# A change to a kernel

A Trainium2 kernel in raw Bass. Each change is traced through the code before it is run; then its result is given, and at the end why.

## The inputs

From the reference program:

~~~python
D_MODEL = 1024
BATCH = 1
SEQ = 512
DEPTH = 2
N_EVEN = (DEPTH + 1) // 2
N_ODD = DEPTH // 2
NSA_HEADS = 8
HEAD_DIM = 64
KV_GROUPS = 2
HEADS_PER_GROUP = NSA_HEADS // KV_GROUPS
N_BRANCH = 3
CMP_BLOCK = 32
CMP_STRIDE = 16
CMP_HIDDEN = 128
SEL_BLOCK = 64
SEL_TOPK = 8
WINDOW = 512
Q_BLOCK = 128
FORCE_BONUS = 1e4
NEG = -1e30
POOL_WIDTH = D_MODEL // 2
POOL_WINDOWS = (2, 4, 8, 16)
POOL_GROUPS = len(POOL_WINDOWS)
POOL_GROUP_DIM = POOL_WIDTH // POOL_GROUPS
NSA_WIDTH = NSA_HEADS * HEAD_DIM
KV_WIDTH = KV_GROUPS * HEAD_DIM
GATE_WIDTH = NSA_HEADS * N_BRANCH
IN_WIDTH = NSA_WIDTH + N_BRANCH * 2 * KV_WIDTH + GATE_WIDTH + POOL_WIDTH
MIX_WIDTH = NSA_WIDTH + POOL_WIDTH
CONV_WIDTH = 31
FFN_HIDDEN = -(-8 * D_MODEL // (3 * 256)) * 256
DEPTH_2 = 1
GLA_HEADS = 4
GLA_DK = 64
GLA_DV = 128
GLA_QK_DIM = GLA_HEADS * GLA_DK
GLA_V_DIM = GLA_HEADS * GLA_DV
GATE_RANK = 16
GATE_NORMALIZER = 16.0
CHUNK = 64
CONV_DIM = 512
CONV_WIDTH_2 = 3
IN_DIM = sum(IN_SPLITS)
def setup_inputs(seed=0):
    out = dict(first_inputs(seed))
    for name, value in second_inputs(seed + 1).items():
        if name != "x":
            out[name + "_2"] = value
    return out
def setup_inputs(seed=0):
    import zlib
    import numpy as np
    out = dict(_drawn_inputs(seed))
    spreads = {}
    factors = {'cmp_pos_k': 8.0,
     'conv_b_pw1': 3.768,
     'conv_ln_b': 4.489,
     'conv_b_pw2': 2.701,
     'b_gate_2': 3.8,
     'gn_g_2': 3.755,
     'ln3_g_2': 27.76}
    for name, (base, spread) in spreads.items():
        noise = np.random.default_rng([zlib.crc32(name.encode()), seed]).standard_normal(out[name].shape)
        drawn = base * np.exp(spread * noise) if base else spread * noise
        out[name] = __import__('jax').numpy.asarray(drawn.astype(out[name].dtype))
    for name, factor in factors.items():
        out[name] = (out[name] * factor).astype(out[name].dtype)
    return out
~~~

## The kernel

This version passes the check below. Parts that the changes do not touch are left out, as marked.

~~~python
from contextlib import ExitStack
import concourse.bass as bass
from concourse import mybir
F32 = mybir.dt.float32
F32R = mybir.dt.float32r
ALU = mybir.AluOpType
ACT = mybir.ActivationFunctionType
AXX = mybir.AxisListType.X
P = 128
S = 512
TB = S // P
# ... lines 12 to 17 stand in the diff
FH = 2816
KF = FH // P
PARTS = (range(0, 12), range(12, KF))
HALF = S // 2
Q4 = KD // 2
# ... lines 23 to 27 left out
NS = P // STRIP
# ... lines 29 to 74 left out
        self.eng, self.sem, self.base, self.j = eng, sem, 0, 0
# ... lines 76 to 80 left out
        self.before = self.base + self.j
# ... lines 82 to 87 left out
def program(nc, t):
    ctx = ExitStack()
    with ctx:
        def sb(name, shape, dt=F32):
            return ctx.enter_context(nc.sbuf_tensor(name, shape, dt))
        sems = {}
        def sem(name):
            if name not in sems:
# ... lines 96 to 118 stand in the diff
        def region(parts, then=()):
            got = []
            with ExitStack() as r:
                for name, shape, dt in parts:
                    got.append(r.enter_context(nc.sbuf_tensor(name, shape, dt)))
                for shared in then:
                    got += region(shared)
            return got
        (q_hi, q_lo, k_hi, k_lo, vf, v_tm, g_tm, vbd, up, wsum, dist, slopes, biast, s_sb, pt, acc, mx, nmx, sm, rec,
         rg, cmx, csm, cmp, kbd, kbd_hi, kbd_lo, ghid, w2c, cvalid, pinv, pt_odd,
         ) = region([
# ... lines 130 to 146 left out
        def probs(p, g, qb):
# ... lines 148 to 150 left out
            return {3: sq[:, g], 2: vf[:, g, 0:w], 0: vf[:, g, 384:S], 1: sqacc[:, g * 256:(g + 1) * 256]}[qb]
# ... lines 152 to 159 left out
        cbias = s_sb[:, 1, 0:TB * 256].rearrange("p (b c) -> p b c", b=TB)
        c2 = acc[:, 0:2, :]
        cmpf = acc[:, 2:4, :].rearrange("p b c -> p (b c)")[:, 0:16 * 62].rearrange("p (k n) -> p k n", k=16)
# ... lines 163 to 172 stand in the diff
        def combo(name):
            if name in SUMS:
                return bt_hi[:, SUMS.index(name)], bt_lo[:, SUMS.index(name)]
            rows, cols = {"B11": (0, 0), "B21": (1, 0), "T4": (0, 1), "B22": (1, 1)}[name]
            return tuple(v[:, rows * Q4:(rows + 1) * Q4, cols * HALF:(cols + 1) * HALF] for v in (act_hi, act_lo))
# ... lines 178 to 183 left out
        def up_banks(dn, u):
            return (ps[5], ps[7], ps[6]) if u % 2 == 0 else tuple(bank(T0[dn] + c) for c in (1, 2, 3))
        z, zc, mean, zsum, z4, diag, z0_hi, minus = region([
            ("z", [P, 2, CPAD + S], F32), ("zc", [P, KD, S], F32), ("mean", [P, S], F32), ("zsum", [P, S], F32),
            ("z4", [P, 2, NS, S + PELAST - NS], F32), ("diag", [P, 2, NS * (PELAST // NS), STRIP], F32),
            ("z0_hi", [P, S], F32R), ("minus", [P, P], F32R),
        ])
        (q2, k2, v2f, v2, gs, cbt, ccx, at, glr, wgu, la, la2, scan1, bc, qkd, glm, kdt, qe) = region([
# ... lines 192 to 203 left out
        pf_hi, pf_lo = region([("pf_hi", [P, 2, S], F32R), ("pf_lo", [P, 2, S], F32R)])
        ps = [ctx.enter_context(nc.psum_tensor(f"ps{i}", [P, S], F32)) for i in range(8)]
        silu = ps[4], ps[6]
        raw_full = [sem("raw_full0"), sem("raw_full1")]
        hi_done, split_done = sem("hi_done"), sem("split_done")
# ... lines 209 to 212 left out
        def shifted(b, i, width):
            src = z[i * STRIP:(i + 1) * STRIP, b, 0:width]
            return bass.AP(src.tensor, src.offset, [src.ap[0], [1, NS], src.ap[1]])
        @block.sync
        def _(sp):
            def load(n, slot, halves):
                if not (isinstance(n, int) and n < 2):
                    sp.wait_ge(split_done, n - 1)
                for dst, src in halves:
                    sp.dma_start(dst, src).then_inc(raw_full[slot], 16)
            def slot8(s):
                return raw[:, s].rearrange("p (k j c) -> p k j c", k=KD, j=2)
            def cols256(w, c0, s):
                v = w.rearrange("(k p) n -> p k n", p=P)
                r = raw[:, s].rearrange("p (k c) -> p k c", k=KD)
                return [(r[:, 0:4, :], v[:, 0:4, c0]), (r[:, 4:8, :], v[:, 4:8, c0])]
            def pair(w, c0, c1, s):
                v = w.rearrange("(k p) n -> p k n", p=P)
                r = slot8(s)
                return [(r[:, :, 0, :], v[:, :, c0]), (r[:, :, 1, :], v[:, :, c1])]
# ... lines 233 to 244 left out
            for half in range(2):
                sp.dma_start(*first_w[half]).then_inc(sem(f"w{half}_in"), 16)
                for c in (2 * half, 2 * half + 1):
# ... lines 248 to 252 left out
            def compress_w(name):
                w1 = t["cmp_k_w1" if name == "ck" else "cmp_v_w1"][0].rearrange("(k p) n -> p k n", p=P)
                straight(name, 1, lambda i, s: [
                    (raw[:, s].rearrange("p (k c) -> p k c", c=P)[:, a:a + 8], w1[:, a:a + 8]) for a in (0, 8)])
# ... lines 257 to 259 left out
            straight("gate", 1, lambda i, s: [
                (raw[:, s, 0:KD * STRIP].rearrange("p (k c) -> p k c", c=STRIP)[:, a:a + 4],
# ... lines 262 to 285 left out
            def stack(m):
                b, width = m % 2, S + petaps(m) - NS
                sp.wait_ge(sem("z_ready"), m + 1)
                sp.wait_ge(sem("conv_done"), m + 1)
                for i in range(NS if m < KD - 1 else NS // 2):
                    sp.dma_start(z4[:, b, i, 0:width], shifted(b, i, width)).then_inc(sem(f"z_stacked{b}"), 16)
# ... lines 292 to 315 left out
            def ple(i, s):
                r = raw[:, s, 0:1280].rearrange("p (k c) -> p k c", c=P)
# ... lines 318 to 325 left out
        def _(pool):
            pool.memset(ones[:, :], 1.0).then_inc(sem("ones_set"), 1)
# ... lines 328 to 338 left out
            def weight_sums(f, up_):
                for part, ks in zip("ab", PARTS):
                    for k in ks:
# ... lines 342 to 346 left out
                        r = raw[:, n % 2].rearrange("p (c t) -> p c t", c=4)
# ... lines 348 to 352 left out
                        pool.tensor_tensor(ssum[:, 0], r[:, 2], r[:, 0], ALU.subtract).then_inc(sem("w_sums"), 1)
# ... lines 354 to 356 left out
                        pool.tensor_tensor(ssum[:, 1], r[:, 3], ssum[:, 0], ALU.subtract).then_inc(sem("w_sums"), 1)
                        pool.wait_ge(sem("up_split"), 3 * u + 1)
                        pool.tensor_tensor(r[:, 1], r[:, 1], ssum[:, 0], ALU.subtract).then_inc(sem("w_sums"), 1)
                        pool.wait_ge(sem("w_sums"), 4 * u + 4)
            def biases_of(r):
                if r >= 2:
                    pool.wait_ge(sem("s_taken"), 3 * (2 * r - 2))
                for g in range(GR):
                    c = r + g * HPG
                    ins = pool.tensor_tensor(biases[r % 2][g], dist[:, :], slopes[:, c:c + 1].broadcast_to([P, S]),
# ... lines 367 to 370 left out
            for gi in range(4):
# ... lines 372 to 381 left out
                pool.tensor_tensor(up[:, gi, PPAD:], src[:, PPAD:], up[:, gi, PPAD:], ALU.subtract)\
# ... lines 383 to 395 left out
            def add_channels(i, m):
# ... lines 397 to 403 left out
                pool.tensor_tensor(sqacc[:, :], sqacc[:, :], sq[:, i % 2], ALU.add).then_inc(sem("sq_added"), 1)
            def diagonals(m):
                j = m % 2
# ... lines 407 to 413 stand in the diff
                parts = [(0, NS * PETAPS // NS, COL["strip_taps"] + m * PETAPS)]
                if m == KD - 1:
                    parts.append((PETAPS, PELAST - PETAPS, COL["strip_last"]))
                for first, count, c in parts:
                    ins = pool.tensor_tensor(diag[:, j, first:first + count], eye.broadcast_to([P, count, STRIP]),
                                             par[:, c:c + count].unsqueeze(2).broadcast_to([P, count, STRIP]), ALU.mult)
# ... lines 420 to 433 left out
            for k in range(OWN, KD):
                pool.tensor_tensor(zc[:, k:k + 1, :], zc[:, k:k + 1, :], mean[:, :].unsqueeze(1), ALU.subtract)\
# ... lines 436 to 445 left out
            def distance(lev):
# ... lines 447 to 452 left out
                ends = b3[:, :, last:last + 1].broadcast_to([P, 2 * S // (2 * m), 2 * m])
                pool.tensor_tensor(d3, *((b3, ends) if lev < len(LEVELS) else (ends, b3)), ALU.subtract)\
# ... lines 455 to 474 left out
        def _(act):
            seq = Chain(act, sem("act_seq"))
            def hi(n, i=0, cols=SLOT):
# ... lines 478 to 484 stand in the diff
                act.activation(sq[:, (k if kk is None else kk) % 2], src, ACT.Square).then_inc(sem("sq_ready"), 1)
            def cast(dst, src, name, scale=1.0):
                act.activation(dst, src, ACT.Copy, scale=scale).then_inc(sem(name), 1)
            def gain(q, k):
                return par[:, bass.ds(NORMS[q] + k, 1)]
            def root(q):
                act.wait_ge(sem("sumsq"), q + (0 if q > LN else 1))
                act.activation(rstd[:, :], ps[4][:, :], ACT.Sqrt, bias=(eps5 if q == LN else eps6)[:, :],
                               scale=1.0 / D).then_inc(sem("std_ready"), 1)
            def root_tokens(q):
                act.wait_ge(sem("sumsq"), q + (0 if q > LN else 1))
                act.activation(tok_rstd, ps[4][:, 0:TB], ACT.Sqrt, bias=(eps5 if q == LN else eps6)[:, :],
                               scale=1.0 / D).then_inc(sem("std_ready"), 1)
            act.wait_ge(sem("consts_set"), 1)
            act.activation(wtap[:, 0, 0:1], eps5[:, :], ACT.Copy)
            act.wait_ge(sem("gains_in"), 16)
# ... lines 501 to 507 stand in the diff
                    cast(act_hi[:, k], x[:, k], "xhi", gain(MIX, k))
            hi(N0["q"])
            for k in range(KD):
# ... lines 511 to 546 left out
            hi(N0["pool"], cols=4 * P)
            act.wait_ge(sem("cmp_pe"), 6)
            act.activation(acc[:, 1], ps[5][:, :], ACT.Copy).then_inc(sem("cmp_act"), 1)
            keys(1, "kvw")
            act.wait_ge(panel_done, N0["kvw"] + 1)
            for gi in range(4):
                act.wait_ge(sem("d_ready"), gi + 1)
                cast(act_hi[:, 4 + gi], up[:, gi, PPAD:], "d_hi")
            for r in (2, 3):
                act.wait_ge(sem("cmp_pe"), r + 5)
                act.activation(acc[:, r], ps[4 + r][:, :], ACT.Copy).then_inc(sem("cmp_act"), 1)
# ... lines 558 to 564 left out
            def copy_pt(p, g):
# ... lines 566 to 569 left out
                act.activation(pts[p % 2][g][:, 0:512], ps[4][:, :], ACT.Copy).then_inc(sem("pt_a"), 1)
                act.wait_ge(sem("pt_ready"), 3 * u + 3)
                act.activation(pts[p % 2][g][:, 1024:1280], ps[6][:, 0:256], ACT.Copy).then_inc(sem("pt_a"), 1)
            def pooled(gi):
                act.wait_ge(*((sem("pooled"), gi + 1) if gi < 3 else (panel_done, N0["pool"] + 1)))
                act.activation(y_f[gi], ps[4 + gi][:, :], ACT.Copy,
# ... lines 576 to 580 left out
            def cast_output(k):
                act.wait_ge(sem("o_added"), 2 * k + 2)
                cast(act_hi[:, k], acc[:, k], "o_hi")
            for p in range(pairs):
# ... lines 585 to 595 left out
                act.activation(factor, factor_bank(p)[:, :], ACT.Copy).then_inc(sem("r_copied"), 1)
                if p < 4:
                    act.wait_ge(bank_free, T0["pool"] + p + 5)
                    cast(act_hi[:, 4 + p], y_f[p], "y_hi")
                elif p < pairs - 1:
                    cast_output(p - 4)
            cast_output(3)
# ... lines 603 to 609 stand in the diff
                if w:
                    act.wait_ge(sem("up_product"), 6 * (w - 1) + (4, 6, 5)[c])
                src = ssum[:, c] if c < 2 else raw[:, n % 2, Q4 * P:2 * Q4 * P]
                act.activation(sw_hi[:, c], src, ACT.Copy)
# ... lines 614 to 617 left out
                act.activation(sum_bank(dn, c)[:, :], src, ACT.Copy).then_inc(sem("sum_hi"), 1)
            def take(u, dn, i):
# ... lines 620 to 624 left out
                dst = (a[:, 0:HALF], t2[:, u % 2, HALF:], t1[:, u % 2, HALF:])[i]
                act.activation(dst, (c, b, a)[i][:, 0:HALF], ACT.Copy).then_inc(sem("taken"), 1)
            def late(f, q, name, use, up_, ahead=0):
                for k in range(KD):
                    if k % 2 == 0 and k // 2 >= ahead:
                        hi(N0[name] + k // 2 + 1)
                    if k == KD - 1:
                        for kk in range(KD - 1):
                            act.wait_ge(sem("act_free"), 7 * use + kk + 1)
                            cast(act_hi[:, kk], x[:, kk], "xhi", gain(q, kk))
                    act.wait_ge(bank_free, T0[name] + k + 5)
                    if k == KD - 1:
                        act.wait_ge(panel_done, N0[name] + 4)
                        cast(act_hi[:, k], x[:, k], "xhi", gain(q, k))
# ... lines 639 to 641 left out
            def ffn(f, q, up, down, qn):
                for part, ks in zip("ab", PARTS):
                    up_, dn, cols = up + part, down + part, len(ks) * P
# ... lines 645 to 647 left out
                    def cast_hidden(u):
# ... lines 649 to 651 left out
                        cast(hid_hi[:, u - KF * f - ks[0]], t1[:, u % 2], "hidden_hi")
                    for k in ks:
                        u, n = KF * f + k, N0[up_] + k - ks[0]
                        first = k == ks[0]
                        if k == 0:
# ... lines 657 to 659 left out
                            cast(flat2(combo("T1")[0]), flat2(n1[:, :, :]), "bt_hi", -1.0)
                            continue
                        if k == 1:
# ... lines 663 to 665 left out
                            cast(flat2(combo("T2")[0]), flat2(tt2[:, :, :]), "bt_hi")
                            cast(flat2(combo("T3")[0]), flat2(tt3[:, :, :]), "bt_hi")
# ... lines 668 to 671 left out
                        if k == 2:
# ... lines 673 to 679 left out
                            cast(combo("T4")[0], tt4[:, :, :], "bt_hi")
# ... lines 681 to 692 left out
                        else:
                            hi(N0[dn], cols=cols)
# ... lines 695 to 729 left out
            for m in range(KD):
# ... lines 731 to 739 left out
                if m == KD - 1:
                    act.wait_ge(sem("ln_pe"), 1)
                    act.activation(mean[:, :], bank(T0["pw1"] + 12)[:, :], ACT.Copy).then_inc(sem("ln_act"), 1)
                    b, width = m % 2, S + petaps(m) - NS
                    act.wait_ge(sem("z_ready"), m + 1)
                    act.wait_ge(sem("conv_done"), m + 1)
                    for i in range(NS // 2, NS):
                        act.dma_start(z4[:, b, i, 0:width], shifted(b, i, width)).then_inc(sem(f"z_stacked{b}"), 16)
# ... lines 748 to 759 left out
            act.activation(tok_rstd, tok_rstd, ACT.Sqrt, bias=eps5[:, :]).then_inc(sem("std_ready"), 1)
            seq.link(act.activation(spare, eps5[:, :], ACT.Silu))
            act.wait_ge(sem("ln_pe"), 2 + 2)
            act.activation(mean[:, :], ps[4][:, :], ACT.Copy).then_inc(sem("ln_act"), 1)
            act.wait_ge(sem("ln_act"), 3)
            for k in range(KD):
# ... lines 766 to 771 left out
                cast(act_hi[:, k], silu[k % 2][:, :], "zhi")
# ... lines 773 to 775 left out
            act.wait_ge(sem("sumsq"), FINAL)
            act.activation(tok_first, ps[4][:, 0:TB], ACT.Sqrt, bias=eps6[:, :], scale=1.0 / D)\
                .then_inc(sem("std_ready"), 1)
            act.wait_ge(sem("second_sum"), 1)
            act.activation(tok_rstd, tok_sum, ACT.Sqrt, bias=eps6[:, :], scale=1.0 / D).then_inc(sem("std_ready"), 1)
# ... lines 781 to 798 left out
            def tap_products(k):
# ... lines 800 to 802 left out
                for tap, dst in enumerate((sq[:, 0], sq[:, 1], t3[:, 0])):
                    col = COL["conv_w_2"] + tap * 4 + k
                    act.activation(dst, ccx[:, k % 2, tap:tap + S], ACT.Copy, scale=par[:, col:col + 1])\
# ... lines 806 to 831 left out
            act.activation(head_rstd[:, :], ps[4][:, 0:GH * TB], ACT.Sqrt, bias=eps6[:, :], scale=1.0 / GDV)\
                .then_inc(sem("go_std"), 1)
            gate_tile(3)
            for k in range(4):
                cast(act_hi[:, 4 + k], cbt[:, k], "yc_hi")
            for h in range(GH):
                act.wait_ge(sem("go_out"), h + 1)
                cast(act_hi[:, h], t1[:, h % 2], "go_hi")
# ... lines 840 to 845 left out
            hi(N0["ple"] + 1, cols=10 * P)
            root(PLE)
            def ple(i, j, more):
                act.wait_ge(bank_free, 4 * i + (T0["ple"] + 2 * j + 5))
                act.activation(t3[:, j], t1[:, j], ACT.Sigmoid).then_inc(sem("ple_sig"), 1)
                if more:
                    hi(N0["ple"] + j + 2, i, cols=10 * P)
# ... lines 853 to 860 left out
        @block.tensor
        def _(pe):
            def mm3(out, lhs, rhs, start, stop):
# ... lines 864 to 872 stand in the diff
                if start:
                    pe.wait_ge(bank_free, i4 + (T + 1))
                for k in ks:
                    if act_wait:
# ... lines 877 to 880 left out
            def panel2(name, j, i=0, lhs=None, act_wait=None, after=None, ks=range(KD)):
                n, T = N0[name] + j, T0[name] + 2 * j
                pe.wait_ge(split_done, 2 * i + (n + 1))
                for c in range(2):
                    f = lhs(n, c) if lhs else (lambda k: slot(n, k, 256, c * P))
# ... lines 886 to 891 left out
            def first_panel(name, act_wait, mid=None):
# ... lines 893 to 895 left out
                for k in range(KD):
# ... lines 897 to 899 left out
                    for c in range(2):
                        ins = mm3(bank(T + c)[:, :], slot(n, k, 256, c * P), act_k(k), k == 0, k == KD - 1)
                        if k == KD - 1:
                            ins.then_inc(panel_done if c else tile_done, 1)
            def last_panel(name):
                n, T = N0[name] + 3, T0[name] + 6
                pe.wait_ge(split_done, n + 1)
                tile(T, 0, lambda k: slot(n, k), act_k, range(KD), tile_done)
                pe.wait_ge(bank_free, T + 2)
                for k in range(KD):
                    mm3(bank(T + 1)[:, :], slot(n, k, 256, P), act_k(k), k == 0, k == KD - 1)\
# ... lines 911 to 917 stand in the diff
                    ins = pe.matmul(ps[4][:, b:b + 1], sqacc[:, b * P:(b + 1) * P], ones[:, 0:1], start=True, stop=True)
                ins.then_inc(sem("sumsq"), 1)
            def repeat_rstd(count, src=tok_rstd, dst=5):
                pe.wait_ge(sem("tok_inv"), count)
                for b in range(TB):
                    ins = pe.matmul(ps[dst][:, b * P:(b + 1) * P], src[:, b:b + 1].broadcast_to([P, P]),
# ... lines 924 to 926 left out
            def halves(T, n, between):
                f = lambda k: slot(n, k)
# ... lines 929 to 931 left out
                tile(T + 1, 0, lambda k: slot(n, k, 256, P), act_k, range(KD), panel_done)
# ... lines 933 to 935 left out
            halves(T0["q"], N0["q"], lambda: sumsq(MIX))
            panel2("q", 1)
            def compress(j, name):
# ... lines 939 to 942 left out
                for k in range(16):
                    w_hi, w_lo = slot(n, k, P)
                    pe.matmul(bank(T)[:, 0:124], w_hi, cmp[:, k].rearrange("p j n -> p (j n)"), start=k == 0, stop=False)
                    ins = pe.matmul(bank(T)[:, 0:62], w_lo, cmp[:, k, 0], start=False, stop=k == 15)
# ... lines 947 to 1065 left out
            def repeat_factors(p):
# ... lines 1067 to 1069 left out
                for qb in range(TB):
                    for g in range(GR):
                        ins = pe.matmul(factor_bank(p)[g * DH:(g + 1) * DH, qb * P:(qb + 1) * P],
                                        rg[:, g, qb:qb + 1].broadcast_to([P, DH]), ident[:, :], start=True, stop=True)
                ins.then_inc(sem("r_ready"), 1)
            n = N0["pool"]
            def pool_groups(gs):
                pe.wait_ge(split_done, n + 1)
                for gi in gs:
                    pe.wait_ge(sem("d_lo"), gi + 1)
                    mm3(ps[4 + gi][:, :], slot(n, gi, P), act_k(4 + gi), True, True)\
# ... lines 1081 to 1105 left out
            weighted(pairs - 1)
            panel2("mix", 0, ks=[4, 5, 6, 7, 0, 1, 2, 3],
                   act_wait=lambda k: (sem("y_lo"), k - 3) if k >= 4 else (sem("o_lo"), k + 1))
            panel2("mix", 1)
# ... lines 1110 to 1116 stand in the diff
                for part, ks in zip("ab", PARTS):
                    up_, dn = up + part, down + part
                    def product(out, w, name, start, sig):
                        b_hi, b_lo = combo(name)
                        for k in range(Q4):
                            w_hi, w_lo = w(k)
                            for lhs, rhs in ((w_hi, b_hi), (w_hi, b_lo), (w_lo, b_hi)):
                                ins = pe.matmul(out[:, 0:HALF], lhs, rhs[:, k], start=start and k == 0 and rhs is b_hi
                                                and lhs is w_hi, stop=k == Q4 - 1 and lhs is w_lo,
                                                skip_group_check=True)
                        ins.then_inc(sig, 1)
                    def fourth(u, n):
                        if u == KF * f + 2:
                            pe.wait_ge(sem("bt_lo"), 4 * f + 4)
                        pe.wait_ge(sem("c22_set"), seven(u) + 1)
                        product(up_banks(dn, u)[0], plain(n, 3), "T4", False, panel_done)
                    for k in ks:
                        u, n = KF * f + k, N0[up_] + k - ks[0]
                        a, b, c = up_banks(dn, u)
                        if k < 2:
# ... lines 1137 to 1139 left out
                            for kk in range(KD):
                                if k == 0 and kk == 5:
                                    sumsq(q)
                                if k == 0:
                                    pe.wait_ge(*act_of(q)(kk))
                                for half, out in enumerate((a, b)):
                                    ins = mm3(out[:, :], slot(n, half * KD + kk, P), act_k(kk), kk == 0, kk == KD - 1)
# ... lines 1147 to 1156 left out
                        if k == 2:
                            pe.wait_ge(sem("bt_lo"), 4 * f + 1)
# ... lines 1159 to 1162 left out
                        if k == 2:
                            pe.wait_ge(sem("bt_lo"), 4 * f + 2)
# ... lines 1165 to 1170 left out
                        if k == 2:
                            pe.wait_ge(sem("bt_lo"), 4 * f + 3)
                        product(a, summed(1), "T3", False, sem("up_product"))
                    fourth(u, n)
                    for m in range(KD):
# ... lines 1176 to 1179 left out
                        tile(T0[dn] + m, 0, lambda k: slot(nd, k, P), lambda k: (hid_hi[:, k], hid_lo[:, k]),
# ... lines 1181 to 1183 left out
            first_panel("pw1", act_of(CONVIN), lambda: sumsq(CONVIN))
            panel2("pw1", 1)
            def convolve(m):
# ... lines 1187 to 1190 left out
                if m:
                    pe.wait_ge(sem("ln_act"), 1)
                    pe.matmul(ps[5 + j][:, :], minus[:, :], z0_hi[:, :], start=True, stop=False)
# ... lines 1194 to 1204 left out
            pe.matmul(bank(T0["pw1"] + 12)[:, :], minus[:, :], z0_hi[:, :], start=True, stop=True)\
# ... lines 1206 to 1238 left out
            tile(T0["glr"], 0, lambda k: slot(n, k), act_k, range(KD), panel_done, act_wait=act_of(GLAIN))
# ... lines 1240 to 1244 left out
            ins.then_inc(sem("sumsq"), 2)
# ... lines 1246 to 1345 left out
            for h in range(GH):
                pe.wait_ge(sem("osq_ready"), h + 1)
                for b in range(TB):
                    ins = pe.matmul(ps[4][:, h * TB + b:h * TB + b + 1], osq[h][:, b * P:(b + 1) * P], ones[:, 0:1],
# ... lines 1350 to 1352 left out
            for h in range(GH):
                for b in range(TB):
                    c = h * TB + b
                    ins = pe.matmul(ps[4 + (h + 1) % 4][:, b * P:(b + 1) * P],
                                    head_rstd[:, c:c + 1].broadcast_to([P, P]), ident[:, :], start=True, stop=True)
# ... lines 1358 to 1364 left out
            def ple(i, j, **kw):
                n, T = N0["ple"] + j, T0["ple"] + 2 * j
                pe.wait_ge(split_done, 2 * i + (n + 1))
                tile(T, 4 * i, lambda k: slot(n, k, P), act_k, range(KD), tile_done, act_wait=kw.get("act_wait"))
                if kw.get("act_wait"):
                    sumsq(PLE)
                    pe.wait_ge(sem("pf_done"), 2)
                tile(T + 1, 4 * i, lambda k: slot(n, KD + k, P), lambda k: (pf_hi[:, k], pf_lo[:, k]), range(2),
# ... lines 1373 to 1379 left out
            repeat_rstd(4)
        @block.vector
        def _(ve):
            seq = Chain(ve, sem("dve_seq"))
# ... lines 1384 to 1390 stand in the diff
                return bank(T0[name] + 2 * j)
            def second(name, j, i=0):
                ve.wait_ge(panel_done, 2 * i + (N0[name] + j + 1))
                return bank(T0[name] + 2 * j + 1)
            def scaled(dst, src, parts=slice(0, P)):
                ve.tensor_tensor(dst, src[parts, :], rstd[parts, :], ALU.mult).then_inc(bank_free, 1)
            def add_square(q, k, kk=None):
# ... lines 1398 to 1400 left out
                ve.tensor_tensor(sqacc[:, :], sqacc[:, :], sq[:, (k if kk is None else kk) % 2], ALU.add)\
# ... lines 1402 to 1404 left out
            def low(dst, src, high, wait, count, sig, scale=None):
                ve.wait_ge(sem(wait), count)
                if scale is None:
                    ve.tensor_tensor(dst, src, high.bitcast(F32), ALU.subtract).then_inc(sem(sig), 1)
                else:
                    ve.scalar_tensor_tensor(out=dst, in0=src, scalar=scale, in1=high.bitcast(F32), op0=ALU.mult,
                                            op1=ALU.subtract).then_inc(sem(sig), 1)
            def low_norm(q, k):
                low(act_lo[:, k], x[:, k], act_hi[:, k], "xhi", ACTS[q] + k + 1, "act", gain(q, k))
            def inv(q):
                ve.wait_ge(sem("std_ready"), q + 1)
                ve.memset(sqacc[:, :], 0.0)
                seq.link(ve.reciprocal(rstd[:, :], rstd[:, :]))
            def inv_tokens(q, count):
                ve.wait_ge(sem("std_ready"), q + 1)
                ve.reciprocal(tok_rstd, tok_rstd).then_inc(sem("tok_inv"), 1)
                if q != OUT:
                    ve.memset(sqacc[:, :], 0.0)
# ... lines 1423 to 1425 left out
            ve.memset(eps6[:, :], 1e-6)
            ve.memset(eps5[:, :], 1e-5).then_inc(sem("consts_set"), 1)
            ve.memset(t1[:, :, :], 0.0).then_inc(bank_free, 4)
            ve.memset(t2[:, :, :], 0.0)
# ... lines 1430 to 1439 stand in the diff
                        ve.wait_ge(sem(f"x{k // 2}_in"), 16)
                    low_norm(MIX, k)
            lo(N0["q"])
            for k in range(KD):
# ... lines 1444 to 1453 left out
            def blocks(j):
                pos = par[:, COL["cmp_pos_v" if j else "cmp_pos_k"]:][:, 0:16]
                for g in range(GR):
                    for h in range(2):
                        src = c2[:, g, 16 * h:16 * h + 16 * NCMP].rearrange("p (n l b) -> p l n b", l=8, b=2)[:, :, :, 0]
                        ins = ve.tensor_tensor(cmpf[:, 8 * h:8 * h + 8, g * NCMP:(g + 1) * NCMP], src,
                                               pos[:, 8 * h:8 * h + 8].unsqueeze(2).broadcast_to([P, 8, NCMP]),
# ... lines 1461 to 1503 left out
            gate_w = raw[:, n % 2, 0:KD * STRIP].rearrange("p (k c) -> p k c", c=STRIP)
            for a, sig in ((0, hi_done), (4, split_done)):
                g = par[:, COL["mix_norm"] + a:COL["mix_norm"] + a + 4].unsqueeze(2).broadcast_to([P, 4, STRIP])
# ... lines 1507 to 1517 left out
            def over(v):
                return v.unsqueeze(2).broadcast_to([P, 32, NCP])
            seq.link(ve.tensor_reduce(cmx[:, :], c3, AXX, ALU.max))
            ve.tensor_tensor(c3, c3, over(cmx[:, :]), ALU.subtract).then_inc(sem("cmp_dve"), 1)
# ... lines 1522 to 1563 left out
            def low_difference(gi):
                low(act_lo[:, 4 + gi], up[:, gi, PPAD:], act_hi[:, 4 + gi], "d_hi", gi + 1, "d_lo")
# ... lines 1566 to 1615 left out
            def low_output(k):
                low(act_lo[:, k], acc[:, k], act_hi[:, k], "o_hi", k + 1, "o_lo")
# ... lines 1618 to 1622 left out
            for p in range(pairs):
# ... lines 1624 to 1642 left out
                if p < 4:
                    low(act_lo[:, 4 + p], y_f[p], act_hi[:, 4 + p], "y_hi", p + 1, "y_lo")
                elif p < pairs - 1:
                    low_output(p - 4)
            lo(N0["pool"] + 1)
            scale_out(pairs - 1)
            low_output(3)
# ... lines 1650 to 1656 stand in the diff
                ve.tensor_tensor(sw_lo[:, c], sum_bank(dn, c)[:, :], sw_hi[:, c].bitcast(F32), ALU.subtract)\
                    .then_inc(sem("up_split") if c < 2 else split_done, 1)
            def summed(f, q, i):
                k, base = Q4 + i, 16 * f + 4 + 3 * i
                for c, (dst, src, other, op) in enumerate(((tt2, x[:, k, HALF:], n1, ALU.add),
                                                           (tt3, x[:, k, HALF:], g12, ALU.subtract),
                                                           (tt4, x[:, k, 0:HALF], tt2, ALU.subtract))):
# ... lines 1664 to 1666 left out
            def late(f, q, name, up_, bias=None, ahead=0):
                for k in range(KD):
# ... lines 1669 to 1678 left out
                    if k < Q4:
                        seq.link(ve.tensor_scalar(g12[:, k], x[:, k, HALF:], gain(q, k), None, ALU.mult))
                        ve.scalar_tensor_tensor(out=n1[:, k], in0=x[:, k, 0:HALF], scalar=gain(q, k), in1=g12[:, k],
                                                op0=ALU.mult, op1=ALU.subtract).then_inc(sem("bt_sum"), 1)
                    elif k < KD - 2:
                        summed(f, q, k - Q4)
# ... lines 1685 to 1693 left out
            def ffn(f, q, up, down, qn):
                for part, ks in zip("ab", PARTS):
                    up_, dn, cols = up + part, down + part, len(ks) * P
                    def gate_first(u):
                        ve.wait_ge(sem("up_product"), 6 * seven(u) + 3)
                        ve.tensor_tensor(t1[:, u % 2, 0:HALF], up_banks(dn, u)[2][:, 0:HALF], rstd[:, 0:HALF], ALU.mult)
                    def gate_second(u):
                        ve.wait_ge(sem("up_product"), 6 * seven(u) + 5)
                        ve.wait_ge(sem("taken"), 3 * seven(u) + 3)
                        half = t1[:, u % 2, HALF:]
                        seq.link(ve.tensor_tensor(half, half, up_banks(dn, u)[1][:, 0:HALF], ALU.add))
                        ve.tensor_tensor(half, half, rstd[:, HALF:], ALU.mult).then_inc(sem("up_summed"), 1)
                    def up_second(u):
                        ve.wait_ge(sem("up_product"), 6 * seven(u) + 6)
                        ve.wait_ge(sem("taken"), 3 * seven(u) + 2)
                        half = t2[:, u % 2, HALF:]
                        ve.tensor_tensor(half, half, up_banks(dn, u)[0][:, 0:HALF], ALU.add).then_inc(sem("c22_set"), 1)
                    def hidden(u, n):
# ... lines 1712 to 1714 left out
                        ve.tensor_tensor(t1[:, j, 0:HALF], up_banks(dn, u)[0][:, 0:HALF], t3[:, j, 0:HALF], ALU.mult)\
                            .then_inc(sem("up_summed"), 1)
                        ve.wait_ge(sem("c22_set"), seven(u) + 1)
                        ve.tensor_tensor(t1[:, j, HALF:], t2[:, j, HALF:], t3[:, j, HALF:], ALU.mult)\
# ... lines 1719 to 1723 left out
                    def whole_hidden(u):
                        j, up_bank = u % 2, up_banks(dn, u)[1]
                        ve.wait_ge(sem("silu_ready"), u + 1)
                        for half, sig in ((slice(0, HALF), "up_summed"), (slice(HALF, S), "hidden_set")):
                            ve.tensor_tensor(t1[:, j, half], up_bank[:, half], t3[:, j, half], ALU.mult)\
                                .then_inc(sem(sig), 1)
                    def low_hidden(u):
                        k = u - KF * f - ks[0]
                        ve.wait_ge(sem("hidden_hi"), u + 1)
                        ve.tensor_tensor(hid_lo[:, k], t1[:, u % 2], hid_hi[:, k].bitcast(F32), ALU.subtract)\
                            .then_inc(sem("hidden_lo"), 1)
                    for k in ks:
# ... lines 1736 to 1741 left out
                        if k == 1:
# ... lines 1743 to 1745 left out
                            low(flat2(combo("T1")[1]), flat2(n1[:, :, :]), flat2(combo("T1")[0]), "bt_hi", 4 * f + 1,
                                "bt_lo", -1.0)
                            low(flat2(combo("T2")[1]), flat2(tt2[:, :, :]), flat2(combo("T2")[0]), "bt_hi", 4 * f + 2,
                                "bt_lo")
                            low_hidden(u - 1)
                            lo_sum(u + 1, dn, 0)
                            low(flat2(combo("T3")[1]), flat2(tt3[:, :, :]), flat2(combo("T3")[0]), "bt_hi", 4 * f + 3,
                                "bt_lo")
                            continue
                        if k == 2:
# ... lines 1756 to 1761 left out
                            low(combo("T4")[1], tt4[:, :, :], combo("T4")[0], "bt_hi", 4 * f + 4, "bt_lo")
# ... lines 1763 to 1774 left out
                        else:
                            lo(N0[dn], cols=cols)
# ... lines 1777 to 1788 left out
                    for m in range(KD):
                        n = N0[dn] + m + 1
                        if m < KD - 1:
                            lo(n, cols=cols)
# ... lines 1793 to 1803 left out
                        if qn == FINAL:
                            for c, total in enumerate((sqacc[:, :], t1[:, 1])):
# ... lines 1806 to 1808 left out
                                    .then_inc(sem("sq_added"), 1)
                            low(act_lo[:, m], x[:, m], act_hi[:, m], "xhi", ACTS[GLAIN] + m + 1, "act",
                                par[:, BOTH + m:BOTH + m + 1])
                        else:
# ... lines 1813 to 1819 stand in the diff
            sums = (ps[4], ps[7])
            def gate_and_value(m):
                value, gate = first("pw1", m), bank(T0["pw1"] + 2 * m + 1)
                ve.tensor_tensor(value[:, :], value[:, :], rstd[:, :], ALU.mult).then_inc(sem("glu_value"), 1)
# ... lines 1824 to 1880 left out
            ve.scalar_tensor_tensor(out=tok_rstd, in0=ps[5][:, 0:TB], scalar=1.0 / D, in1=tok_sum, op0=ALU.mult,
                                    op1=ALU.subtract).then_inc(sem("ln_dve"), 1)
# ... lines 1883 to 1885 left out
            for k in range(OWN):
                ins = ve.tensor_tensor(zc[:, k], zc[:, k], spread[:, :], ALU.subtract)
            seq.link(ins)
            ve.wait_ge(sem("rstd_repeated"), 1)
            for k in range(KD + 1):
# ... lines 1891 to 1896 left out
                if k:
                    low(act_lo[:, k - 1], silu[(k - 1) % 2][:, :], act_hi[:, k - 1], "zhi", k, "zlo")
            ve.memset(sqacc[:, :], 0.0)
# ... lines 1900 to 1907 left out
            ve.memset(sqacc[:, :], 0.0)
# ... lines 1909 to 1964 left out
            def add_self(c):
                for half in range(2):
                    ve.wait_ge(sem("self_scores"), 2 * c + half + 1)
# ... lines 1968 to 1972 left out
                    ve.wait_ge(sem("self_added"), 2 * c + half + 1)
# ... lines 1974 to 2096 left out
    end = np.arange(NCP)[None, None, :] * 16 + 31
# ... lines 2098 to 2157 left out
~~~

## The check

Each version is built for the chip and then run in the instruction-level simulator with its race detector on. The run must end, and the outputs must be finite and agree with the reference within bounds. A version can fail by a data race, a semaphore race, a deadlock, NaN or inf, wrong values, a read of memory that it has not written, or a refusal by the build. The simulator fills memory that was never written with NaN and refuses most reads of bytes that still belong to an earlier tile.

## Change 1, to the kernel above

~~~diff
--- before.py
+++ after.py
@@ -12,6 +12,7 @@
 D = 1024
 KD = D // P
 SLOT = 2048
+SKEW = 48
 NH, GR, HPG, DH = 8, 2, 4, 64
 NCMP = 31
 NCP = 32
@@ -96,23 +97,26 @@
                 sems[name] = ctx.enter_context(nc.semaphore(name))
             return sems[name]
         raw = sb("raw", [P, 2, SLOT])
-        whi = sb("whi", [P, 2, SLOT], F32R)
-        wlo = sb("wlo", [P, 2, SLOT], F32R)
         x = sb("x", [P, KD, S])
-        act_hi = sb("act_hi", [P, KD, S], F32R)
-        act_lo = sb("act_lo", [P, KD, S], F32R)
         rstd = sb("rstd", [P, S])
         sq = sb("sq", [P, 2, S])
         sqacc = sb("sqacc", [P, S])
-        ones = sb("ones", [P, P])
+        ones = sb("ones", [P, 1])
         ident = sb("ident", [P, P])
         par = sb("par", [P, 4 * P])
-        eps6 = sb("eps6", [P, 1])
-        eps5 = sb("eps5", [P, 1])
         t1 = sb("t1", [P, 2, S])
         t2 = sb("t2", [P, 2, S])
         t3 = sb("t3", [P, 2, S])
+        w0 = sb("w0", [P, SKEW + 2 * SLOT], F32R)
+        eps6 = sb("eps6", [P, 1])
+        eps5 = sb("eps5", [P, 1])
         wtap = sb("wtap", [P, 2, CONV])
+        w1 = sb("w1", [P, SKEW + 2 * SLOT], F32R)
+        act_hi = sb("act_hi", [P, KD, S], F32R)
+        act_lo = sb("act_lo", [P, KD, S], F32R)
+        def w_of(n, skew=SKEW):
+            w = (w0, w1)[n % 2]
+            return w[:, skew:skew + SLOT], w[:, skew + SLOT:skew + 2 * SLOT]
         tok_rstd = wtap[:, 1, 0:TB]
         spare = wtap[:, 1, CONV - 1:CONV]
         tok_first, tok_sum = wtap[:, 1, TB:2 * TB], wtap[:, 1, 2 * TB:3 * TB]
@@ -163,10 +167,10 @@
         y_f = [t1[:, 0], t1[:, 1], t3[:, 0], t3[:, 1]]
         q_f, k_f = up[:, :, PPAD:], t2
         kvc = pc_t = pt[:, 0:2 * S].rearrange("p (j t) -> p j t", j=2)
-        hid_hi, hid_lo, bt_hi, bt_lo, sw_hi, sw_lo, ssum = region([
+        hid_hi, hid_lo, bt_hi, bt_lo, ssum, _, sw_hi, sw_lo = region([
             ("hid_hi", [P, 12, S], F32R), ("hid_lo", [P, 12, S], F32R), ("bt_hi", [P, 3, Q4, HALF], F32R),
-            ("bt_lo", [P, 3, Q4, HALF], F32R), ("sw_hi", [P, 3, Q4 * P], F32R), ("sw_lo", [P, 3, Q4 * P], F32R),
-            ("ssum", [P, 2, Q4 * P], F32),
+            ("bt_lo", [P, 3, Q4, HALF], F32R), ("ssum", [P, 2, Q4 * P], F32), ("pad_sw", [P, 80], F32),
+            ("sw_hi", [P, 3, Q4 * P], F32R), ("sw_lo", [P, 3, Q4 * P], F32R),
         ])
         g12, n1, tt2, tt3, tt4 = region([(name, [P, Q4, HALF], F32) for name in ("g12", "n1", "tt2", "tt3", "tt4")])
         SUMS = ("T1", "T2", "T3")
@@ -407,7 +411,8 @@
                 n = N0["pw1"] + m + 1
                 pool.wait_ge(hi_done, n + 1)
                 pool.wait_ge(split_done, n)
-                pool.tensor_tensor(wlo[:, n % 2], raw[:, n % 2], whi[:, n % 2].bitcast(F32), ALU.subtract)\
+                w_hi, w_lo = w_of(n)
+                pool.tensor_tensor(w_lo, raw[:, n % 2], w_hi.bitcast(F32), ALU.subtract)\
                     .then_inc(split_done, 1)
                 pool.wait_ge(sem("conv_done"), m + 1)
                 eye = par[:, COL["strip_eye"]:COL["strip_eye"] + STRIP].unsqueeze(1)
@@ -478,7 +483,7 @@
                 act.wait_ge(raw_full[n % 2], 32 * i + 32 * ((n + 1) // 2))
                 if n >= 2:
                     act.wait_ge(panel_done, 2 * i + (n - 1))
-                act.activation(whi[:, n % 2, 0:cols], raw[:, n % 2, 0:cols], ACT.Copy).then_inc(hi_done, 1)
+                act.activation(w_of(n)[0][:, 0:cols], raw[:, n % 2, 0:cols], ACT.Copy).then_inc(hi_done, 1)
             def square(q, k, src, kk=None):
                 if q or k >= 2:
                     act.wait_ge(sem("sq_added"), k + (8 * q - 1))
@@ -501,7 +506,7 @@
             for half in range(2):
                 act.wait_ge(sem(f"w{half}_in"), 16)
                 a = slice(half * SLOT // 2, (half + 1) * SLOT // 2)
-                act.activation(whi[:, 0, a], raw[:, 0, a], ACT.Copy).then_inc(hi_done if half else sem("w0_hi"), 1)
+                act.activation(w_of(0)[0][:, a], raw[:, 0, a], ACT.Copy).then_inc(hi_done if half else sem("w0_hi"), 1)
                 for k in range(4 * half, 4 * half + 4):
                     if k % 2 == 0:
                         act.wait_ge(sem(f"x{k // 2}_in"), 16)
@@ -603,7 +608,7 @@
             def hi_panel(u, n):
                 act.wait_ge(sem("w_sums"), 4 * seven(u) + 1)
                 act.wait_ge(panel_done, n - 1)
-                act.activation(whi[:, n % 2], raw[:, n % 2], ACT.Copy).then_inc(hi_done, 1)
+                act.activation(w_of(n, 0)[0], raw[:, n % 2], ACT.Copy).then_inc(hi_done, 1)
             def hi_sum(u, n, dn, c):
                 w = seven(u)
                 act.wait_ge(sem("w_sums"), 4 * w + 2 + c)
@@ -864,9 +869,9 @@
                 pe.matmul(out, lhs[0], rhs[0], start=start, stop=False)
                 pe.matmul(out, lhs[0], rhs[1], start=False, stop=False)
                 return pe.matmul(out, lhs[1], rhs[0], start=False, stop=stop)
-            def slot(n, k, width=256, c0=0):
+            def slot(n, k, width=256, c0=0, skew=SKEW):
                 a = slice(k * width + c0, k * width + c0 + P)
-                return whi[:, n % 2, a], wlo[:, n % 2, a]
+                return tuple(w[:, a] for w in w_of(n, skew))
             def act_k(k):
                 return act_hi[:, k], act_lo[:, k]
             def tile(T, i4, lhs, rhs, ks, sig, start=True, stop=True, act_wait=None, last=True):
@@ -911,7 +916,7 @@
                         .then_inc(sem("act_free") if k < KD - 1 else panel_done, 1)
             def sumsq(q):
                 pe.wait_ge(sem("sq_added"), 8 * q + 8)
-                pe.matmul(ps[4][:, :], ones[:, :], sqacc[:, :], start=True, stop=True).then_inc(sem("sumsq"), 1)
+                pe.matmul(ps[4][:, :], ones[:, :].broadcast_to([P, P]), sqacc[:, :], start=True, stop=True).then_inc(sem("sumsq"), 1)
             def sums_of_tokens(q):
                 pe.wait_ge(sem("sq_added"), 8 * q + 8)
                 for b in range(TB):
@@ -1110,7 +1115,7 @@
             panel2("mix", 0, 1)
             last_panel("mix")
             def plain(n, c):
-                return lambda k: slot(n, c * Q4 + k, P)
+                return lambda k: slot(n, c * Q4 + k, P, skew=0)
             def summed(c):
                 return lambda k: (sw_hi[:, c, k * P:(k + 1) * P], sw_lo[:, c, k * P:(k + 1) * P])
             def ffn(f, q, up, down):
@@ -1384,7 +1389,8 @@
             def lo(n, i=0, cols=SLOT):
                 ve.wait_ge(hi_done, 2 * i + (n + 1))
                 a = slice(0, cols)
-                ve.tensor_tensor(wlo[:, n % 2, a], raw[:, n % 2, a], whi[:, n % 2, a].bitcast(F32), ALU.subtract)\
+                w_hi, w_lo = w_of(n)
+                ve.tensor_tensor(w_lo[:, a], raw[:, n % 2, a], w_hi[:, a].bitcast(F32), ALU.subtract)\
                     .then_inc(split_done, 1)
             def first(name, j, i=0):
                 ve.wait_ge(tile_done, 2 * i + (F0[name] + j + 1))
@@ -1430,10 +1436,11 @@
             ve.memset(t3[:, :, :], 0.0)
             seq.link(ve.memset(sqacc[:, :], 0.0))
             ve.wait_ge(sem("gains_in"), 16)
+            w_hi, w_lo = w_of(0)
             for half in range(2):
                 a = slice(half * SLOT // 2, (half + 1) * SLOT // 2)
                 ve.wait_ge(hi_done if half else sem("w0_hi"), 1)
-                ve.tensor_tensor(wlo[:, 0, a], raw[:, 0, a], whi[:, 0, a].bitcast(F32), ALU.subtract)\
+                ve.tensor_tensor(w_lo[:, a], raw[:, 0, a], w_hi[:, a].bitcast(F32), ALU.subtract)\
                     .then_inc(split_done if half else sem("w0_lo"), 1)
                 for k in range(4 * half, 4 * half + 4):
                     if k % 2 == 0:
@@ -1650,7 +1657,8 @@
             ve.memset(sqacc[:, :], 0.0)
             def lo_panel(u, n):
                 ve.wait_ge(hi_done, n + 1)
-                ve.tensor_tensor(wlo[:, n % 2], raw[:, n % 2], whi[:, n % 2].bitcast(F32), ALU.subtract)\
+                w_hi, w_lo = w_of(n, 0)
+                ve.tensor_tensor(w_lo, raw[:, n % 2], w_hi.bitcast(F32), ALU.subtract)\
                     .then_inc(sem("up_split"), 1)
             def lo_sum(u, dn, c):
                 ve.wait_ge(sem("sum_hi"), 3 * seven(u) + 1 + c)
@@ -1813,7 +1821,7 @@
                             add_square(qn, m)
                             low(act_lo[:, m], x[:, m], act_hi[:, m], "xhi", ACTS[qn] + m + 1, "act", gain(qn, m))
             ffn(0, FFN1, "up1", "dn1", CONVIN)
-            ve.tensor_scalar(minus[:, :], ones[:, :], -1.0 / P, None, ALU.mult)
+            ve.memset(minus[:, :], -1.0 / P)
             ve.memset(z[:, 0, 0:CPAD], 0.0).then_inc(sem("conv_done"), 2)
             ve.memset(z[:, 1, 0:CPAD], 0.0).then_inc(sem("zc_ready"), 2)
             inv(CONVIN)
~~~

### Trace

1. Hunks in order.
   - `SKEW = 48` is added.
   - `whi`, `wlo` become `w0`, `w1`, each [P, 48 + 4096] F32R, reached through `w_of(n, skew)`. `ones` shrinks to [P, 1], and `eps6`, `eps5`, `act_hi`, `act_lo` move.
   - The FFN region is reordered: `ssum`, a pad of 80, `sw_hi`, `sw_lo`.
   - `diagonals` on Pool writes `w_lo` of `w_of(n)`.
   - `hi`, the first-panel cast and `hi_panel` on ACT write through `w_of`, and `hi_panel` uses skew 0.
   - `slot` takes a skew, `sumsq` broadcasts `ones`, and `plain` uses skew 0.
   - `lo`, the first split and `lo_panel` on DVE follow, with `lo_panel` at skew 0.
   - `minus` is set by `memset` in place of `tensor_scalar`.

2. Addresses. At skew 48, high is columns 48:2096 and low is 2096:4144, and 48 + 4096 = 4144 is the tensor's width. At skew 0, high is 0:2048 and low is 2048:4096. Both fit, and within one skew the halves are disjoint. Across skews, 2048:2096 is high under 48 and low under 0, an overlap that the old separate buffers did not have.

3. Do writers and readers of one panel agree on the skew? `hi` and `lo` use 48. `panel2`, `first_panel`, `last_panel`, `halves`, `compress`, `pool_groups` and the down tiles call `slot` with its default, 48. `hi_panel` and `lo_panel` use 0, and `plain`, which feeds `fourth`, uses 0. The first two up panels call `slot(n, half * KD + kk, P)`, so they need `hi` and `lo`. `hi_panel` waits on `w_sums` at `4 * seven(u) + 1`, a count that belongs to seven-product panels, whereas panels with `k < 2` run plain `mm3`. Some of the calls that fill those two panels stand in omitted lines. Pool's pw1 low uses `w_of(n)`, matching the convolution-side `hi` and `slot`. The printed pairs agree.

4. Can a skew-48 high cast overwrite a skew-0 low that PE still reads? Take down panel n after up panel n-2 in the same parity. `hi` does `act.wait_ge(panel_done, 2 * i + (n - 1))`, so with i = 0 panels 0 through n-2 must have signalled. For an up panel the signal is on the last matmul of `product(..., plain(n, 3), "T4", False, panel_done)`. The Trainium skill's TensorE page says matmuls start and complete in program order, so that signal covers every earlier product of the panel. Columns 2048:2096 are free by then.

5. The reverse change, a skew-0 high after a skew-48 panel: `hi_panel` waits `panel_done, n - 1`, the same count. It writes 0:2048, which touches only old high and the unused first 48. `lo_panel` then writes 2048:4096, crossing old high at 2048:2096. It waits `hi_done, n + 1`, and that increment follows ACT's `panel_done` wait, so the order carries over. A late DVE read of old high is also excluded, since panel n-2 consumed the low half which that same read produced. This closes.

6. Is `n` always a Python integer, as `(w0, w1)[n % 2]` needs? `hi` already indexes the Python list `raw_full[n % 2]` and branches on `n >= 2`, so it is one there. `slot` and `lo` get the same `N0[...] + j` values, and the repeat count is the separate `i`. In the ple loop the parity comes from `N0["ple"] + j`. The names are safe in printed code: `w1` inside `compress_w` is local, and `w_hi, w_lo = w_of(0)` on DVE is shadowed by locals in `lo` and `lo_panel`.

7. First panel: ACT writes 48:1072, then 1072:2096; DVE writes low 2096:3120, then 3120:4144, behind `w0_hi` and `hi_done`. PE's `slot(0, k)` at width 256 reads those bytes. Every byte read has a writer.

8. Region reorder. `hid_hi` 24 KiB, `hid_lo` 24 KiB, `bt_hi` and `bt_lo` 12 KiB each end at 72 KiB, unmoved relative to the base. `ssum` goes from 84–88 to 72–76 KiB; `sw_hi` starts at 76 KiB + 320 bytes and `sw_lo` ends at 88 KiB + 320. The eight names match the eight entries in order. Could moved bytes alias a live tensor of another region? `g12` to `tt4` take 20 KiB from the base, far below. Attention tensors end when `acc` is split: `low_output(3)` signals `o_lo`, the mix panel waits on it, and up panel 2's raw load follows up panel 0's split, whose `hi` waits for mix panels. GLA writes that come from projections come after PE's last up product. Any early load of `wgu` is in omitted lines, and its offset cannot be formed.

9. Space. The persistent tensors grow by 33152 − 32768 = 384 bytes and lose 508 on `ones`, so they shrink by 124 before rounding. The FFN region grows by 320, which matters only if it is the largest region, and at 88 KiB that gives a net of 196 bytes before rounding. The total cannot be formed.

10. `ones[:, :].broadcast_to([P, P])` as the stationary operand has free step 0, the form which `repeat_rstd` uses with `src[:, b:b + 1].broadcast_to([P, P])`. Column b of the stationary is 1.0 for every b, so the sum is unchanged. The other printed reads are `ones[:, 0:1]`, inside width 1. `pool.memset(ones[:, :], 1.0)` fills the whole of it.

11. `ve.memset(minus[:, :], -1.0 / P)` writes an F32R tensor. The value is −2^-7, exact under any rounding, so values match the former product. Its place on DVE is the same, followed by the `z` memset that raises `conv_done`; no wait leaves with the old line, and it no longer reads `ones`. Is a memset with F32R output legal? The Trainium skill does not say. It gives memset no dtype restriction, but this is the one operand form with no printed twin.

12. Low subtractions take `w_hi.bitcast(F32)` of a 2-D slice, a 4-byte view starting 192 bytes in. The Trainium skill's SBUF page asks for element alignment, and 192 is a multiple of 4. Legal.

13. Weighing. No certain fault was found. The riskiest new access is the overlap at columns 2048:2096, closed by `act.wait_ge(panel_done, 2 * i + (n - 1))`. What remains is the F32R memset at the build and unseen region neighbours. The forecast is a pass, with a build refusal as the main alternative.

Verdict before the run: it passes the check (chance of passing: 70 in 100).

### Result

The version was refused by the build.

~~~text
AssertionError: memset: ap has dtype dt.float32r, which MEMSET cannot write (the compiler back end fails NEFF generation with NCC_IXCG864, an ISA check); memset a float32 bitcast of the access pattern instead, ap.bitcast(dt.float32), which fills it with the constant's float32 bits (a float32r matmul truncates the low 12 mantissa bits of whatever the tile holds)
  line 2163, in kernel: program(nc, tensors)
  line 1386, in program: @block.vector
  line 1824, in _: ve.memset(minus[:, :], -1.0 / P)
~~~

## Trying a fix

Step 11 asked whether a memset with F32R output is legal and step 13 kept it as the main risk. The build answers no at `ve.memset(minus[:, :], -1.0 / P)`: MEMSET cannot write dt.float32r. The repair needs a float32 view of `minus`; the constant -2^-7 has twelve zero low mantissa bits, so truncation leaves it whole.

~~~diff
--- before.py
+++ after.py
@@ -1822,5 +1822,5 @@
                             low(act_lo[:, m], x[:, m], act_hi[:, m], "xhi", ACTS[qn] + m + 1, "act", gain(qn, m))
             ffn(0, FFN1, "up1", "dn1", CONVIN)
-            ve.memset(minus[:, :], -1.0 / P)
+            ve.memset(minus[:, :].bitcast(F32), -1.0 / P)
             ve.memset(z[:, 0, 0:CPAD], 0.0).then_inc(sem("conv_done"), 2)
             ve.memset(z[:, 1, 0:CPAD], 0.0).then_inc(sem("zc_ready"), 2)
~~~

The bitcast view covers the same bytes with a dtype that MEMSET may write, and `bitcast(F32)` is already used on F32R slices. No wait or count changes. Two risks remain: a build check may want the float32r operand of the matmul on `minus` written as float32r, and the refusal may have hidden a fault in the moved region. The message itself proposes this form, so a pass is more likely. Chance of passing: 77 in 100.

The patched version passed the check.

The run confirms that the float32 view of `minus` is enough: the build accepts the memset, and the check finds no other fault in the change. The patched version was not run on a chip. The patch cures the fault and gives up nothing: no wait is added and every part of the change stays. The other memsets that are printed write tensors declared F32, so none needs the same mending.

## Why change 1 failed

The deciding rule is the build's own, taken from its message: an instruction may fill a tile only in a dtype that this instruction can write, whatever constant it carries. Before the change, `ve.tensor_scalar(minus[:, :], ones[:, :], -1.0 / P, None, ALU.mult)` filled the same tile, and the build accepted that instruction with this output. The change swapped the instruction and kept the operand.

On a chip. The build refuses this version, so no program exists and nothing reaches a chip.

The trace in hindsight. Step 11 reached the exact line and asked the right question, then left it open, and step 13 still forecast a pass, with a build refusal as the main alternative. Finding no restriction stated is not a permission. The printed code gave a hint: every other printed memset target whose declaration is printed (`ones`, `eps6`, `eps5`, `t1`, `t2`, `t3`, `sqacc`, `z`) is F32, and F32R tensors are otherwise printed as outputs of arithmetic or activation instructions. That makes the form doubtful; the refusal itself rests on the build's rule. The remark that the value is exact under any rounding was right, but concerns values, not legality. The overlap of columns 2048:2096 in steps 4 and 5 was not the fault; the patched version keeps that layout and passes.

To carry over. When an edit swaps the instruction that fills a float32r tensor, check that the new instruction may write that dtype; a memset may not, and the message proposes a float32 bitcast of the access pattern instead.
